# A change to a kernel

A Trainium2 kernel in raw Bass. Each change is traced through the code before it is run; then its result is given, and at the end why.

## The inputs

From the reference program:

~~~python
D_MODEL = 1024
BATCH = 1
SEQ = 512
DEPTH = 2
DEC_BATCH = 1
DEC_SEQ = 32
PAST_LEN = 256
CHUNK = 64
HEAD_DIM = 64
N_HEADS_A = 8
N_HEADS_B = 8
WIDTH_A = N_HEADS_A * HEAD_DIM
WIDTH_B = N_HEADS_B * HEAD_DIM
MIX_WIDTH = WIDTH_A + WIDTH_B
IDX_HEADS = 8
IDX_DIM = 64
TOPK_MAX = 256
Q_BLOCK = 128
N_BUCKETS = 32
T5_MAX_DISTANCE = 128
D_FF = 2816
CONV_WIDTH = 3
EPS = 1e-6
PROJ_SPLITS = (WIDTH_A, WIDTH_A, WIDTH_A, WIDTH_B, WIDTH_B, WIDTH_B, IDX_HEADS * IDX_DIM, IDX_DIM, IDX_HEADS)
PROJ_WIDTH = 3 * WIDTH_A + 3 * WIDTH_B + IDX_HEADS * IDX_DIM + IDX_DIM + IDX_HEADS
kernel_name = "hybrid_stickbreaking_dsa_convffn_step"
_drawn_inputs = setup_inputs
def setup_inputs(seed: int = 0) -> dict:
    key = jax.random.key(seed)
    ks = jax.random.split(key, 20)
    f32 = jnp.float32
    nrm = lambda k, shape, s=1.0: jax.random.normal(k, shape, f32) * s
    return {
        "x_prompt": nrm(ks[0], (BATCH, SEQ, D_MODEL)),
        "x_sample": nrm(ks[1], (DEC_BATCH, DEC_SEQ, D_MODEL)),
        "cache_a_k": nrm(ks[2], (DEPTH, DEC_BATCH, PAST_LEN, N_HEADS_A, HEAD_DIM)),
        "cache_a_v": nrm(ks[3], (DEPTH, DEC_BATCH, PAST_LEN, N_HEADS_A, HEAD_DIM)),
        "cache_b_k": nrm(ks[4], (DEPTH, DEC_BATCH, PAST_LEN, N_HEADS_B, HEAD_DIM)),
        "cache_b_v": nrm(ks[5], (DEPTH, DEC_BATCH, PAST_LEN, N_HEADS_B, HEAD_DIM)),
        "cache_idx_k": nrm(ks[6], (DEPTH, DEC_BATCH, PAST_LEN, IDX_DIM)),
        "state_ffn_conv": nrm(ks[7], (DEPTH, DEC_BATCH, CONV_WIDTH - 1, 2 * D_FF)),
        "rel_bias": nrm(ks[8], (N_BUCKETS, N_HEADS_B), 0.5),
        "norm1": 1.0 + nrm(ks[9], (DEPTH, D_MODEL), 0.01),
        "w_in": nrm(ks[10], (DEPTH, D_MODEL, PROJ_WIDTH), D_MODEL ** -0.5),
        "q_norm": 1.0 + nrm(ks[11], (DEPTH, HEAD_DIM), 0.01),
        "k_norm": 1.0 + nrm(ks[12], (DEPTH, HEAD_DIM), 0.01),
        "w_out": nrm(ks[13], (DEPTH, MIX_WIDTH, D_MODEL), MIX_WIDTH ** -0.5),
        "norm2": 1.0 + nrm(ks[14], (DEPTH, D_MODEL), 0.01),
        "w_up": nrm(ks[15], (DEPTH, D_MODEL, 2 * D_FF), D_MODEL ** -0.5),
        "conv_w": nrm(ks[16], (DEPTH, CONV_WIDTH, 2 * D_FF), CONV_WIDTH ** -0.5),
        "conv_b": nrm(ks[17], (DEPTH, 2 * D_FF), 0.01),
        "w_down": nrm(ks[18], (DEPTH, D_FF, D_MODEL), D_FF ** -0.5),
    }
def setup_inputs(seed=0):
    import zlib
    import numpy as np
    out = dict(_drawn_inputs(seed))
    spreads = {}
    factors = {'q_norm': 8.0, 'k_norm': 6.074, 'norm2': 3.924, 'conv_b': 4.445}
    for name, (base, spread) in spreads.items():
        noise = np.random.default_rng([zlib.crc32(name.encode()), seed]).standard_normal(out[name].shape)
        drawn = base * np.exp(spread * noise) if base else spread * noise
        out[name] = __import__('jax').numpy.asarray(drawn.astype(out[name].dtype))
    for name, factor in factors.items():
        out[name] = (out[name] * factor).astype(out[name].dtype)
    return out
~~~

## The kernel

This version passes the check below. Parts that the changes do not touch are left out, as marked.

~~~python
from contextlib import ExitStack
import math
import numpy as np
import concourse.bass as bass
from concourse import mybir
F32 = mybir.dt.float32
F32R = mybir.dt.float32r
BF16 = mybir.dt.bfloat16
ALU = mybir.AluOpType
ACT = mybir.ActivationFunctionType
P = 128
DM, SEQ, DEPTH, DEC, PAST = 1024, 512, 2, 32, 256
CHUNK, HD, NH, IDX_HEADS = 64, 64, 8, 8
DFF = 2816
EPS = 1e-6
N_BUCKETS, T5_MAX = 32, 128
TOK = SEQ + DEC
HALF = TOK // 2
KT = DM // P
PAIRS = NH // 2
QB = SEQ // P
KS = PAST + DEC
SKB = 3
TOPK_P = min(256, SEQ // 4)
TOPK_S = min(256, (PAST + DEC) // 4)
FT = DFF // P
PARTS = [8, 8, FT - 16]
UFT = 2 * FT
BIG = float(2.0 ** 100)
OUTSIDE = -3.0e38
TAKEN = -3.35e38
TAKEN_MAX = -3.2e38
AHEAD = KT - 2
X_CHUNKS = 4
LINE = 640
REL0 = 511
ZCAP = 40.0
COLS = [SEQ - c * P for c in range(QB)]
WOFF = [sum((b + 1) * P for b in range(c)) for c in range(QB + 1)]
def t5_bucket_of(rel):
    half, exact = N_BUCKETS // 2, N_BUCKETS // 4
    base = half if rel > 0 else 0
    n = abs(rel)
    if n < exact:
        return base + n
    large = exact + int(np.float32(np.log(np.float32(n / exact)) / np.float32(math.log(T5_MAX / exact)))
                        * np.float32(half - exact))
    return base + min(large, half - 1)
def constants():
    k, q = np.arange(P)[:, None], np.arange(P)[None, :]
    ident = (k == q)
    f = np.stack([ident, np.ones((P, P)), (k // HD == q // HD)]).astype(np.float32)
    neg = np.stack([-(k >= q).astype(np.float32), -np.ones((P, P))]).astype(np.float32)
    rep = (k % DEC == q % DEC) & (k < DEC)
    b = np.stack([ident, np.where(k >= q, -BIG, 0.0), rep]).astype(np.float32)
    hot = np.zeros((N_BUCKETS, LINE), np.float32)
    for r in range(LINE):
        hot[t5_bucket_of(r - REL0), r] = 1.0
    return f, neg, b, hot
class Events:
    def __init__(self, sem, keys, by=1):
        by_layer = keys if isinstance(keys, dict) else {l: keys for l in range(DEPTH)}
        self.sem = sem
        self.nth = {}
        for l in range(DEPTH):
            for k in by_layer[l]:
                assert (l, k) not in self.nth
                self.nth[(l, k)] = (len(self.nth) + 1) * by
        self.total = len(self.nth) * by
    def at(self, layer, key):
        return self.nth[(layer, key)]
    def last(self, layer, key):
        return self.nth[(layer - 1, key)]
def product(kind, i):
    return [("G", kind, i, 0), ("G", kind, i, 1)]
B_TILES = [(2 * p + e, b) for p in range(PAIRS) for b in range(QB) for e in range(2)] + [("s", 0), ("s", 1)]
# ... lines 77 to 80 left out
    def take():
        half = halves.pop(0)
        if half[3] == 1:
            leave.append(("E", *half[1:3]))
        return [half]
    def left():
        unit = leave.pop(0)
        if unit[1] in ("ak", "bv"):
            turn.append(("T", *unit[1:]))
        return [unit]
    def turned():
        return [turn.pop(0)] if turn else []
# ... lines 93 to 106 left out
def b_phase():
    n = len(B_TILES) // 2
    first, half, after = ({j: [] for j in range(n + 1)} for _ in range(3))
    for q in range(PAIRS - 1):
        p, j = q + 1, QB * q
        k = product("bk", p)
        first[j] += [("BR", j)]
        half[j] += (k[0:1] if q else []) + [("N", "bq", p), ("Y", "bq", p)]
        first[j + 1] += [("M", "bq", p), ("W", "bq", p), ("BR", j + 1)]
        half[j + 1] += [k[1], ("E", "bk", p)]
        after[j + 1] += [("S", "bk", p)]
        first[j + 2] += [("N", "bk", p), ("BR", j + 2), ("Y", "bk", p), ("M", "bk", p), ("W", "bk", p)]
        first[j + 3] += [("T", "bk", p - 1), ("BR", j + 3)]
        if p < PAIRS - 1:
            later = product("bq", p + 1)
            half[j + 2] += [later[0]]
            half[j + 3] += [later[1], ("E", "bq", p + 1)]
            after[j + 3] += [("S", "bq", p + 1)]
    last = QB * (PAIRS - 1)
    value = product("bv", PAIRS - 1)
    half[last - 2] += [value[0]]
    half[last] += [value[1], ("E", "bv", PAIRS - 1)]
    first[last + 1] += [("T", "bk", PAIRS - 1), ("T", "bv", PAIRS - 1)]
    half[last + 2] += [("G", "wo", 0, 0)]
    half[last + 4] += [("G", "wo", 1, 0)]
    for j in range(last, n):
        first[j] += [("BR", j)]
    for j in (0, 4, 4, 8, 8):
        first[j] += [("TOPK", 1)]
    for j in (3, 3, 7, 7):
        after[j] += [("TOPK", 1)]
    for p, j in enumerate((1, 1, 5, 9)):
        after[j] += [("QS", p)]
    for j in range(KT // 2):
        after[(9, 11, 11, 12)[j]] += [("O", j)]
    s = []
    for j in range(n + 1):
        if j < n:
            s += [("BL", j), ("BX", 2 * j), ("BX", 2 * j + 1)]
        s += first[j] + half[j]
        if j >= 2 and B_TILES[2 * j - 4][1] == QB - 1:
            s += [("BV", (j - 2) // QB)]
        if j:
            s += [("BT", 2 * j - 2), ("BT", 2 * j - 1)]
        s += after[j]
    s += [("BV", "s")]
    return s
def layer_steps(l):
    halves = product("ik", 0)
    norm = [("R", 1), ("Y", "R", 1), ("M", "R", 1), ("E", "ik", 0)]
    s = [("LK", "i"), halves[0], halves[1], ("LG",)]
    first, second = product("iq", 0), product("iq", 1)
# ... lines 159 to 175 left out
    for st in a_phase():
        s.append(st)
        if l == 0 and st[0] == "AX" and st[1] < 2:
            s += [("strip", 2 * st[1]), ("strip", 2 * st[1] + 1)] + [("sbias", 4 * st[1] + i) for i in range(4)]
        if st == ("AP", NH - 1):
            s += [("strip", h) for h in range(NH // 2, NH)]
    s += b_phase()
    s += [("O", j) for j in range(KT // 2, KT)]
    s += [("G", "wo", 0, 1), ("E", "wo", 0), ("X", 2, 0), ("G", "wo", 1, 1), ("E", "wo", 1), ("X", 2, 1)]
    for m in range(2, KT):
        s += product("wo", m) + [("E", "wo", m), ("X", 2, m)]
    f = 0
    for part, n in enumerate(PARTS):
        for j in range(n):
            if f + j == 0:
# ... lines 191 to 197 left out
        last = part == len(PARTS) - 1
# ... lines 199 to 215 left out
def schedule():
    bodies = [layer_steps(l) for l in range(DEPTH)]
    units = [st[1:3] for st in bodies[0] if st[0] == "G" and st[3] == 1]
# ... lines 219 to 227 left out
        for st in body:
# ... lines 229 to 237 left out
    return units, out
def ring_before(i, n, slots, total=None):
    if i >= slots:
        return True, i - slots
    return False, max(j for j in range(n) if j % slots == i % slots)
def trunk(nc, io, out):
    units, steps = schedule()
    NU = len(units)
    unit_no = {u: n for n, u in enumerate(units)}
    RAW, SPLIT = 2, 2
    def of_layers(wanted, name=lambda st: st):
        return {l: [name(st) for at, st in steps if at == l and wanted(st)] for l in range(DEPTH)}
# ... lines 250 to 256 left out
        early = ("G", "iq", 1)
# ... lines 258 to 270 left out
    with ctx:
        def sb(name, shape, dt=F32):
            return ctx.enter_context(nc.sbuf_tensor(name, shape, dt))
        def sem(name):
            return ctx.enter_context(nc.semaphore(name))
# ... lines 276 to 278 left out
        with ExitStack() as early:
            def eb(name, shape, dt=F32):
                return early.enter_context(nc.sbuf_tensor(name, shape, dt))
# ... lines 282 to 284 left out
        with ExitStack() as pro:
            x_nat = pro.enter_context(nc.sbuf_tensor("x_nat", [P, QB, DM], F32))
            xs_nat = pro.enter_context(nc.sbuf_tensor("xs_nat", [DEC, DM], F32))
        act_hi = sb("act_hi", [P, PARTS[0], TOK], F32R)
        act_lo = sb("act_lo", [P, PARTS[0], TOK], F32R)
        strip = sb("strip", [P, NH, SEQ])
        bias_s = sb("bias_s", [P, 2, KS])
        raw = sb("raw", [P, RAW, KT, P])
        w_hi = sb("w_hi", [P, SPLIT, KT, P], F32R)
        w_lo = sb("w_lo", [P, SPLIT, KT, P], F32R)
        q_t = sb("q_t", [P, 2, TOK])
        k_t = sb("k_t", [P, 2, TOK])
        ik_t = sb("ik_t", [P, TOK])
        iks_t = sb("iks_t", [P, KS])
        q_smp = sb("q_smp", [P, PAIRS, 2, DEC])
        ks_t = {"a": sb("ksa_t", [P, PAIRS, KS]), "b": sb("ksb_t", [P, PAIRS, KS])}
        vs_nat = {"a": sb("vsa", [P, SKB, NH * HD]), "b": sb("vsb", [P, SKB, NH * HD])}
        cache = sb("cache", [P, 2, NH * HD])
# ... lines 303 to 311 left out
        with ExitStack() as same:
            work = same.enter_context(nc.sbuf_tensor("work", [P, WOFF[QB]], F32))
# ... lines 314 to 336 left out
        U = TOK + 4
# ... lines 338 to 342 left out
        g_ps = [ctx.enter_context(nc.psum_tensor(f"g_ps{i}", [P, 2, 512], F32)) for i in range(2)]
        a_pair = [ctx.enter_context(nc.psum_tensor(f"a_ps{i}", [P, 2, 512], F32)) for i in range(2)]
        a_ps = [a_pair[i // 2][:, i % 2, :] for i in range(4)]
        slots = g_ps + a_pair
        def gslot(l, key):
            return slots[slot_of[(l, key)]]
        line_dram = nc.dram_tensor("bias_line", (NH, LINE), F32, kind="Internal").ap()
        turns_dram = nc.dram_tensor("bias_turns", (NH, P, LINE), F32, kind="Internal").ap()
        def ev(name, keys, by=1):
            return Events(sem(name), keys, by)
        def loaded_at(n):
            return 16 * (n // RAW + 1)
        loaded = [sem(f"loaded{i}") for i in range(RAW)]
        hi_done = sem("hi_done")
        lo_done = sem("lo_done")
        g_full = ev("g_full", ends)
        g_free = [ev(f"g_free{i}", {l: [key for at, key in slot_uses[i] if at == l] for l in range(DEPTH)}) for i in range(4)]
        par_in = ev("par_in", ["p"], 16 * 5)
        gains_in = ev("gains_in", ["g"], 32)
        cache_in = {k: ev("cache_in_" + k, ["k"], 32 if k == "i" else 16) for k in "abi"}
        vcache_in = {k: ev("vcache_in_" + k, ["v"], 16) for k in "ab"}
        x_keys = of_layers(lambda st: st[0] == "X")
# ... lines 365 to 377 left out
        t_done = ev("t_done", of_layers(lambda st: st[0] == "T"))
        rows_out = ev("rows_out", [("ik",)] + [(n, p) for n in ("ak", "bk") for p in range(PAIRS)], 32)
        v_out = ev("v_out", ["a", "b"], 48)
        ikdup = ev("ikdup", ["i"], 32)
        kc_done = ev("kc_done", ["i", "a", "b"])
        IB = QB + 1
        itiles = [(p, b, e) for p in range(PAIRS) for b in range(1, IB) for e in range(2)]
        def score_of(b):
            if b == QB:
                return score[0:DEC, WOFF[QB] - P:]
            return score[:, WOFF[b] - P:WOFF[b + 1] - P]
# ... lines 389 to 404 left out
        o_out = ev("o_out", [("a", p) for p in range(PAIRS)] + [("a", "s")] + [("b", p) for p in range(PAIRS)] + [("b", "s")])
        btiles = B_TILES
        bl_full = ev("bl_full", btiles)
        b_max = ev("b_max", btiles)
        b_exp = ev("b_exp", btiles)
        b_rcp = ev("b_rcp", list(range(len(btiles) // 2)))
        b_nrm = ev("b_nrm", btiles)
        bt_full = ev("bt_full", btiles)
        bt_out = ev("bt_out", btiles)
        o_hi = ev("o_hi", list(range(KT)))
        o_split = ev("o_split", list(range(KT)))
        c_tap = ev("c_tap", [(n, f) for f in range(FT) for n in ("ua", "ug")])
        c_done = ev("c_done", [(n, f) for f in range(FT) for n in ("ua", "ug")])
        silu = ev("silu", list(range(FT)))
        a_prod = ev("a_prod", list(range(FT)))
        a_hi = ev("a_hi", list(range(FT)))
        a_lo = ev("a_lo", list(range(FT)))
# ... lines 422 to 445 left out
        def gview(l, key, parts=P):
            return gslot(l, key)[0:parts, :, 0:HALF]
        def halves(ap):
            return ap.rearrange("p (a b) -> p a b", a=2)
        def unit_shape(n):
            kind, i = units[n]
            if kind == "ik":
                return KT, HD + IDX_HEADS
            if kind == "wd":
                return PARTS[i // KT], P
            return KT, P
        def unit_source(l, n):
# ... lines 458 to 468 left out
            else:
                W = NH * HD
# ... lines 471 to 476 left out
        def q_slot(kind, p):
            return q_use.index((kind, p)) % 2
        def k_slot(kind, p):
            return k_use.index((kind, p)) % 2
        def swap_of(kind, p):
            return strip[:, NH // 2 + (q_slot(kind, p) if kind == "aq" else 2 + k_slot(kind, p)), :]
        def rows_source(kind, p):
            if kind in ("av", "bv"):
                return (nraw, vb)[p % 2][:]
            return k_t[:, k_slot(kind, p), :]
        def z_view(c):
            bank, off = [(0, 0), (1, 0), (2, 0), (1, COLS[1])][c]
            return a_ps[bank][:, off:off + COLS[c]]
        def w_view(t, c):
            off = [0, 512, 1024, 512 + COLS[1]][c]
            return t[:, off:off + COLS[c]]
        ZB = [(0, 512), (512, 512), (1024, 256)]
        SPLIT_W = [512, COLS[1], 256]
        sp_hi = act_hi[:, PAIRS:KT, :].rearrange("p a b -> p (a b)")
        def relu_of(i):
            return prob[:, i % 4, :]
        def a_wts(h, j):
            o, w = ZB[j]
            if h % 2 == 0:
                return wts[:, o:o + w]
            return prob[:, j, 0:w]
        def bt_bank(i):
            t = btiles[i]
            if t[0] != "s" and t[1] < 2:
                return a_ps[2][:, (i % 2) * 256:(i % 2) * 256 + 256]
            return a_ps[2 + i % 2]
        def pair_weights(w, e, c):
            if w == "b":
                return w_view((wts, work)[e], c)
            bank, off = [(0, 0), (1, 0), (2, 0), (1, COLS[1])][c]
            return a_wts(e, bank)[:, off:off + COLS[c]]
        def prob_f(j):
            return prob[:].rearrange("p a b -> p (a b)")[:, 0:TOK] if j % 2 == 0 else nraw[:]
        def norm_raw(kind):
            return nraw[:] if kind == "bq" else o_t[:, KT - 1, :]
        sq_keys = [st for l, st in steps if st[0] == "S" and l == 0]
        def sq_slot(key):
            return sq[:, sq_keys.index(key) % 2, :]
        def x_high(act, which, j):
            act.activation(prob_f(j), x_t[:, j, :], ACT.Copy, scale=gains[:, which - 1, j:j + 1])
            act.drain()
            act.activation(h_hi[:, j, :], prob_f(j), ACT.Copy).then_inc(xg_done.sem, 1)
        def squares(dve, j):
            part, total = sq[:, 0, :], sq[:, 1, :]
            if j == 0:
                dve.tensor_tensor(total, x_t[:, 0, :], x_t[:, 0, :], ALU.mult)
            else:
                dve.tensor_tensor(part, x_t[:, j, :], x_t[:, j, :], ALU.mult)
                dve.drain()
                dve.tensor_tensor(total, total, part, ALU.add)
            dve.drain()
            if j == KT - 1:
                dve.sem_inc(sqx_done.sem, 1)
        def x_low(pool, j):
            pool.tensor_tensor(h_lo[:, j, :], prob_f(j), h_hi[:, j, :].bitcast(F32), ALU.subtract).then_inc(x_split.sem, 1)
        def norm_width(kind):
            return DM if kind == "R" else HD
        def total_of(l, key):
            return a_pair[0][:, :, 0:HALF] if key[0] == "R" else gview(l, ("N", *key))
        def freed(eng, l, key):
            eng.sem_inc(g_free[slot_of[(l, key)]].sem, 1)
        row_keys = [k for l, k in rows_out.nth if l == 0]
        def prev_rows(eng, l, kind, p):
            i = row_keys.index((kind, p) if kind != "ik" else ("ik",))
            if i:
                eng.wait_ge(rows_out.sem, rows_out.at(l, row_keys[i - 1]))
            else:
                if l:
                    eng.wait_ge(tail_out.sem, tail_out.last(l, "t"))
        def idx_blocks(half):
            return (range(1, 3), range(3, IB))[half]
        def idx_shape(b):
            return (b * P, (b + 1) * P, P) if b < QB else (SEQ, KS, DEC)
        def b_width(t):
            return KS if t[0] == "s" else (t[1] + 1) * P
        o_keys = [k for l, k in o_full.nth if l == 0]
        def o_high(j):
            return act_lo[:, (j + KT // 2) % KT, :]
        def f_place(f):
            part = 0
            while f >= PARTS[part]:
                f -= PARTS[part]
                part += 1
            return part, f
        def idle_products(pe, bank, n):
            for _ in range(n):
                pe.matmul(bank[:, HALF:512], ident_b, cb[:].rearrange("p a b -> p (a b)")[:, 0:512 - HALF], start=False, stop=False, skip_group_check=True)
        def v_product(pe, l, w, p):
            if w == "b" or p == 0:
                pe.wait_ge(t_done.sem, t_done.at(l, ("T", w + "v", p if w == "b" else PAIRS - 1)))
            key = o_keys[o_keys.index((w, p)) - 1]
            if o_keys.index((w, p)):
                pe.wait_ge(o_out.sem, o_out.at(l, key))
            for c in range(QB):
                for e in range(2):
                    d = slice(e * HD, (e + 1) * HD)
                    mm = pe.matmul(a_ps[3][d, c * P:SEQ], v_nat[:, c, p * P + e * HD:p * P + (e + 1) * HD], pair_weights(w, e, c),
                                   start=(c == 0), stop=(c == QB - 1), skip_group_check=True)
            mm.then_inc(o_full.sem, 1)
        def sample_values(pe, w, at):
            for p in range(PAIRS):
                for kb in range(SKB):
                    r = P if kb < 2 else DEC
                    for e in range(2):
                        o = at(p, kb) + e * DEC
                        mm = pe.matmul(a_ps[3][e * HD:(e + 1) * HD, p * DEC:(p + 1) * DEC], vs_nat[w][0:r, kb, p * P + e * HD:p * P + (e + 1) * HD],
                                       wts[0:r, o:o + DEC], start=(kb == 0), stop=(kb == SKB - 1), skip_group_check=True)
            return mm
        def user_done(eng, l, kind, p):
            def w(e, key):
                eng.wait_ge(e.sem, e.at(l, key))
# ... lines 593 to 604 left out
        def q_free(eng, l, kind, p):
            same, m = ring_before(q_use.index((kind, p)), len(q_use), 2)
            if same or l:
                user_done(eng, l if same else l - 1, *q_use[m])
        def k_free(eng, l, kind, p):
            same, m = ring_before(k_use.index((kind, p)), len(k_use), 2)
            if same or l:
                user_done(eng, l if same else l - 1, *k_use[m])
        def topk_rounds(dve, l):
            prompt = [(P, score_of(b), excl[:, WOFF[b]:WOFF[b + 1]]) for b in range(1, QB)]
            sample = [(DEC, score_of(QB), excl_s[:])]
            if l:
                dve.wait_ge(bl_full.sem, bl_full.last(l, ("s", 1)))
            for b in range(1, QB):
                dve.memset(score_of(b)[0:CHUNK, b * P + CHUNK:(b + 1) * P], OUTSIDE)
# ... lines 620 to 635 left out
        def o_evac(dve, l, w, h):
            dve.wait_ge(o_full.sem, o_full.at(l, (w, h)))
            if (w, h) == ("a", 0):
                if l:
                    dve.wait_ge(g_full.sem, g_full.last(l, ("G", "wd", 3 * KT - 1)))
            t0 = 0 if w == "a" else PAIRS
            if h == "s":
                dve.tensor_copy(o_t[:, t0:t0 + PAIRS, SEQ:TOK], a_ps[3][:, 0:PAIRS * DEC].rearrange("p (t q) -> p t q", t=PAIRS))
            else:
                dve.tensor_copy(o_t[:, t0 + h, 0:SEQ], a_ps[3])
            dve.drain()
            dve.sem_inc(o_out.sem, 1)
        block = ctx.enter_context(nc.Block())
        @block.sync
        def _(sp):
# ... lines 651 to 653 left out
            for l, st in steps:
# ... lines 655 to 698 left out
                    sp.wait_ge(xg_done.sem, xg_done.at(l, ("X", 1, KT - 1)))
# ... lines 700 to 703 left out
                elif k == "LK":
# ... lines 705 to 721 left out
                    if l:
                        sp.wait_ge(o_out.sem, o_out.last(l, (w, "s")))
                    src = io["cache_a_v" if w == "a" else "cache_b_v"][l][0].rearrange("(t p) h d -> p t (h d)", p=P)
                    sp.dma_start(vs_nat[w][:, 0:2, :], src).then_inc(vcache_in[w].sem, 16)
                elif k == "E" and st[1] == "ik":
                    sp.wait_ge(e_done.sem, e_done.at(l, st))
                    sp.dma_start(ik_t[HD:P, :], ik_t[0:HD, :]).then_inc(ikdup.sem, 16)
                    sp.dma_start(iks_t[HD:P, PAST:KS], ik_t[0:HD, SEQ:TOK]).then_inc(ikdup.sem, 16)
                elif k == "G" and st[1] in ("aq", "ak") and st[3] == 1:
                    kind, p = st[1], st[2]
                    sp.wait_ge(e_done.sem, e_done.at(l, ("E", kind, p)))
# ... lines 733 to 740 left out
                elif k == "T":
# ... lines 742 to 750 left out
                    elif p == PAIRS - 1:
                        for t in range(2):
                            sp.dma_start(out["p_" + kind][l].rearrange("(t p) d -> p t d", p=P)[:, 2 * t:2 * t + 2, :], v_nat[:, 2 * t:2 * t + 2, :]).then_inc(v_out.sem, 16)
                        sp.dma_start(out["s_" + kind][l], vs_nat[kind[0]][0:DEC, 2, :]).then_inc(v_out.sem, 16)
                elif k == "tail":
                    sp.wait_ge(tail_nat_done.sem, tail_nat_done.at(l, "t"))
# ... lines 757 to 763 left out
        def _(act):
# ... lines 765 to 770 left out
            for l, st in steps:
                k = st[0]
                if k == "C":
                    n = st[1]
                    kt, c = unit_shape(n % NU)
                    act.wait_ge(loaded[n % RAW], loaded_at(n))
                    if n >= SPLIT:
                        before = n - SPLIT
                        act.wait_ge(g_full.sem, g_full.at(before // NU, ("G", *units[before % NU])))
                    act.activation(w_hi[:, n % SPLIT, 0:kt, 0:c], raw[:, n % RAW, 0:kt, 0:c], ACT.Copy).then_inc(hi_done, 1)
                elif k == "X":
                    _, which, j = st
                    i = x_order.index((l, st))
                    if which == 1 and l == 0:
                        act.wait_ge(pro_free, j + 1)
                    elif which == 1:
# ... lines 787 to 789 left out
                        act.wait_ge(g_full.sem, g_full.last(l, ("G", "ug", FT - 1)))
                    else:
                        act.wait_ge(gains_in.sem, gains_in.at(l, "g"))
                        act.wait_ge(x_new.sem, x_new.at(l, ("wo", j)))
                        act.wait_ge(g_full.sem, g_full.at(l, ("G", "bk", PAIRS - 1)))
                    if i >= 2:
                        act.wait_ge(x_split.sem, x_split.at(*x_order[i - 2]))
                    x_high(act, which, j)
                elif k == "line":
                    act.wait_ge(pro_lined, 1)
                    act.activation(line_sb.rearrange("p (a b) -> p a b", a=2), a_pair[0][0:NH, :, 0:LINE // 2], ACT.Copy).then_inc(pro_bias, 1)
                elif k == "SX":
                    j = st[1]
# ... lines 803 to 809 left out
                    act.wait_ge(e_done.sem, e_done.at(l, ("E", st[1], st[2])))
# ... lines 811 to 829 left out
                elif k == "T":
# ... lines 831 to 833 left out
                    if kind in ("av", "bv"):
                        cols = slice(p * P, (p + 1) * P)
                        if p == 0 and kind == "av":
                            if l:
                                act.wait_ge(g_full.sem, g_full.last(l, ("G", "wd", 3 * KT - 1)))
                            if l:
                                act.wait_ge(v_out.sem, v_out.last(l, "b"))
                        if kind == "bv":
                            act.wait_ge(o_full.sem, o_full.at(l, ("a", p)))
                            act.wait_ge(v_out.sem, v_out.at(l, "a"))
                        act.activation(v_nat[:, :, cols], g[:, 0, :].rearrange("p (t c) -> p t c", t=QB), ACT.Copy)
                        if p == 0:
# ... lines 846 to 882 left out
                elif k == "AP":
                    h = st[1]
                    for j in (1, 2, 0):
                        o, w = ZB[j][0], SPLIT_W[j]
                        act.wait_ge(a_sp.sem, a_sp.at(l, (h, j)))
                        if h == 0 and j == 1:
                            if l:
                                act.wait_ge(g_full.sem, g_full.last(l, ("G", "wd", 3 * KT - 1)))
                        act.activation(sp_hi[:, o:o + w], work[:, o:o + w], ACT.Copy).then_inc(s_hi.sem, 1)
                elif k == "AX":
                    h = st[1]
# ... lines 894 to 919 left out
                elif k == "BT":
# ... lines 921 to 924 left out
                    if t[0] == "s":
                        act.activation(wts[:, t[1] * 384:t[1] * 384 + 256], src[:, 0:256], ACT.Copy)
                        act.activation(wts[0:DEC, t[1] * 384 + 256:t[1] * 384 + 384], src[0:DEC, 256:384], ACT.Copy).then_inc(bt_out.sem, 1)
                    else:
                        b = t[1]
# ... lines 930 to 932 left out
                        ins = act.activation(dst, src[:, 0:n * P].rearrange("p (c q) -> p c q", q=P), ACT.Copy)
                        if b == QB - 1:
                            ins = act.activation(w_view(dest, b), src[:, b * P:(b + 1) * P], ACT.Copy)
                        ins.then_inc(bt_out.sem, 1)
                elif k == "O":
                    j = st[1]
                    act.wait_ge(o_out.sem, o_out.at(l, ("a" if j < PAIRS else "b", "s")))
                    if j == 0:
                        act.wait_ge(tk_done.sem, tk_done.at(l, "s"))
                    if j == PAIRS:
                        act.wait_ge(v_out.sem, v_out.at(l, "b"))
                    act.activation(o_high(j), o_t[:, j, :], ACT.Copy).then_inc(o_hi.sem, 1)
                elif k == "QS":
                    pair = st[1]
                    act.wait_ge(r_done.sem, r_done.at(l, ("bq", pair)))
                    act.wait_ge(o_full.sem, o_full.at(l, ("a", "s")))
                    for e in range(2):
                        r = slice(e * HD, (e + 1) * HD)
                        act.activation(q_smp[r, pair, e, :], q_t[r, q_slot("bq", pair), SEQ:TOK], ACT.Copy)
# ... lines 952 to 964 left out
                elif k == "F":
# ... lines 966 to 975 left out
                    if j == 0:
                        if part:
                            act.wait_ge(g_full.sem, g_full.at(l, ("G", "wd", part * KT - 1)))
                        else:
                            act.wait_ge(g_full.sem, g_full.at(l, ("G", "wo", KT - 1)))
                    for lo, src in ((0, cbuf["ua"][:, 0:SEQ]), (SEQ, cbuf["ua"][:, SEQ + 2:U - 2])):
                        ins = act.activation(act_hi[:, j, lo:lo + (SEQ if lo == 0 else DEC)], src, ACT.Copy)
# ... lines 983 to 1002 left out
        def _(pe):
# ... lines 1004 to 1013 left out
            for l, st in steps:
                k = st[0]
                if st[:3] in used:
                    g = gslot(l, st[:3])
                    if not (k == "G" and st[3] == 1):
# ... lines 1019 to 1024 left out
                        elif slot == 3 and first:
                            pe.wait_ge(o_out.sem, o_out.at(l, ("b", "s")))
                            pe.wait_ge(bt_out.sem, bt_out.at(l, ("s", 1)))
                        elif slot == 3 and turn == 0:
                            pe.wait_ge(sqx_added, KT)
                        elif turn:
                            pe.wait_ge(g_free[slot].sem, g_free[slot].at(*mine[turn - 1]))
                if k == "G":
                    n = unit_no[(st[1], st[2])]
                    kind, i = units[n]
                    kt, c = unit_shape(n)
                    s = (l * NU + n) % SPLIT
                    if st[3] == 0:
                        pe.wait_ge(lo_done, l * NU + n + 1)
                    elif (kind, i) == ("wo", 0):
                        idle_products(pe, g[:, 0, :], 12)
                    for j in range(st[3] * kt // 2, (st[3] + 1) * kt // 2):
                        xh, xl = h_hi[:, j, :], h_lo[:, j, :]
                        if kind == "ik":
                            pe.wait_ge(x_split.sem, x_split.at(l, ("X", 1, j)))
                        if (kind, i) == ("ua", 0):
                            pe.wait_ge(x_split.sem, x_split.at(l, ("X", 2, j)))
                        if kind == "wd":
                            xh, xl = act_hi[:, j, :], act_lo[:, j, :]
                            if i % KT == 0:
                                pe.wait_ge(a_lo.sem, a_lo.at(l, sum(PARTS[:i // KT]) + j))
                        if kind == "wo":
                            xh, xl = o_high(j), act_hi[:, j, :]
                            if i < 2:
                                pe.wait_ge(o_split.sem, o_split.at(l, j))
                        for a in range(2):
                            mov = slice(a * HALF, (a + 1) * HALF)
                            pe.matmul(g[0:c, a, 0:HALF], w_hi[:, s, j, 0:c], xh[:, mov], start=(j == 0), stop=False)
                            pe.matmul(g[0:c, a, 0:HALF], w_hi[:, s, j, 0:c], xl[:, mov], start=False, stop=False)
                        for a in range(2):
                            mov = slice(a * HALF, (a + 1) * HALF)
                            mm = pe.matmul(g[0:c, a, 0:HALF], w_lo[:, s, j, 0:c], xh[:, mov], start=False, stop=(j == kt - 1))
                    if st[3] == 1:
                        mm.then_inc(g_full.sem, 1)
                elif k == "line":
                    pe.wait_ge(v_done.sem, v_done.at(l, ("R", 1)))
                    pe.wait_ge(pro_hot, 32)
                    for i in range(2):
                        mm = pe.matmul(a_ps[i][0:NH, 0:LINE // 2], wts[0:N_BUCKETS, 0:NH], work[0:N_BUCKETS, i * LINE // 2:(i + 1) * LINE // 2], start=True, stop=True)
                    mm.then_inc(pro_lined, 1)
                elif k == "par":
# ... lines 1071 to 1104 left out
                elif k == "T":
# ... lines 1106 to 1109 left out
                        pe.wait_ge(e_done.sem, e_done.at(l, ("E", kind, p)))
                    c = HD + IDX_HEADS if kind == "ik" else P
                    src = rows_source(kind, p)[0:c]
                    for t in range(QB):
                        pe.transpose(g[:, 0, t * P:t * P + c], src[:, t * P:(t + 1) * P], ident[0:c, 0:c])
                    pe.transpose(g[0:DEC, 1, 0:c], src[:, SEQ:TOK], ident[0:c, 0:c]).then_inc(g_full.sem, 1)
                elif k == "tail":
                    pe.wait_ge(a_hi.sem, a_hi.at(l, FT - 1))
# ... lines 1118 to 1120 left out
                elif k == "IDX":
                    p = st[1]
                    pe.wait_ge(e_done.sem, e_done.at(l, ("E", "iq", p)))
                    if st[1:] == (0, 0):
                        pe.wait_ge(ikdup.sem, ikdup.at(l, "i"))
                        pe.wait_ge(kc_done.sem, kc_done.at(l, "i"))
                        if l:
                            pe.wait_ge(o_out.sem, o_out.last(l, ("b", "s")))
                        pe.wait_ge(v_done.sem, v_done.at(l, ("R", 1)))
                        if l:
                            pe.wait_ge(g_free[3].sem, g_free[3].last(l, slot_last[(3, l - 1)]))
                        else:
                            pe.wait_ge(g_free[3].sem, g_free[3].at(l, ("G", "iq", 1)))
# ... lines 1134 to 1146 left out
                    pe.wait_ge(e_done.sem, e_done.at(l, ("E", "ak", p)))
# ... lines 1148 to 1283 left out
        def _(dve):
# ... lines 1285 to 1293 left out
            for l, st in steps:
# ... lines 1295 to 1383 left out
                    dve.wait_ge(g_full.sem, g_full.at(l, ("G", kind, p)))
# ... lines 1385 to 1401 left out
                            dve.wait_ge(x_split.sem, x_split.at(l, ("X", 1, KT - 1)))
# ... lines 1403 to 1406 left out
                        dve.tensor_tensor(halves(dst), gview(l, ("G", kind, p), c), halves(rstd[0:c, :]), ALU.mult)
# ... lines 1408 to 1410 left out
                            dve.tensor_tensor(halves(ik_t[0:HD, :]), gview(l, ("G", kind, p), HD), halves(rstd[0:HD, :]), ALU.mult)
# ... lines 1412 to 1418 left out
                            dve.wait_ge(sq_done.sem, sq_done.at(l, sq_keys[sq_keys.index(("S", kind, p)) - 1]))
# ... lines 1420 to 1470 left out
                                    dve.wait_ge(g_full.sem, g_full.last(l, ("G", "wd", 3 * KT - 1)))
# ... lines 1472 to 1482 left out
                elif k == "AZ":
# ... lines 1484 to 1490 left out
                    for j in (1, 2, 0):
                        o, w = ZB[j]
                        dve.tensor_scalar(work[:, o:o + w], a_ps[j][:, 0:w], ZCAP, None, ALU.min).then_inc(a_min.sem, 1)
                elif k == "AP":
                    h = st[1]
# ... lines 1496 to 1499 left out
                    dve.wait_ge(s_hi.sem, s_hi.at(l, (h, 0)))
                    dve.tensor_tensor(sp_lo[:, 0:SPLIT_W[0]], work[:, 0:SPLIT_W[0]], sp_hi[:, 0:SPLIT_W[0]].bitcast(F32), ALU.subtract).then_inc(s_lo0.sem, 1)
                elif k == "ASZ":
                    dve.wait_ge(az_full.sem, az_full.at(l, "s"))
                    dve.wait_ge(as_full.sem, as_full.at(l, NH - 1))
                    views = ((P, 0, 512, a_ps[0]), (DEC, 512, 256, a_ps[1]))
                    for j, (r, o, w, z) in enumerate(views):
                        dve.tensor_scalar(work[0:r, o:o + w], z[0:r, 0:w], ZCAP, None, ALU.min).then_inc(a_min.sem, 1)
                elif k == "ASP":
                    views = ((P, 0, 512, a_ps[0]), (DEC, 512, 256, a_ps[1]))
# ... lines 1510 to 1516 left out
                elif k == "BL":
# ... lines 1518 to 1521 left out
                    for i in (2 * st[1], 2 * st[1] + 1):
                        t = btiles[i]
                        w = b_width(t)
                        dve.wait_ge(bl_full.sem, bl_full.at(l, t))
                        if i >= 4:
                            dve.wait_ge(bt_full.sem, bt_full.at(l, btiles[i - 4]))
                        else:
                            dve.wait_ge(x_split.sem, x_split.at(l, ("X", 1, KT - 1)))
# ... lines 1530 to 1533 left out
                        dve.drain()
                        dve.tensor_scalar(stat[:, i % 4, 1:2], stat[:, i % 4, 0:1], -1.0, None, ALU.mult).then_inc(b_max.sem, 1)
                elif k == "BR":
                    j = st[1]
# ... lines 1538 to 1540 left out
                elif k == "BV":
                    o_evac(dve, l, "b", st[1])
                elif k == "O":
                    j = st[1]
                    dve.wait_ge(o_hi.sem, o_hi.at(l, j))
                    dve.tensor_tensor(act_hi[:, j, :], o_t[:, j, :], o_high(j).bitcast(F32), ALU.subtract).then_inc(o_split.sem, 1)
        @block.gpsimd
        def _(pool):
            for l, st in steps:
                k = st[0]
                if k == "C":
                    n = st[1]
                    kt, c = unit_shape(n % NU)
                    pool.wait_ge(hi_done, n + 1)
                    s = n % SPLIT
                    pool.tensor_tensor(w_lo[:, s, 0:kt, 0:c], raw[:, n % RAW, 0:kt, 0:c], w_hi[:, s, 0:kt, 0:c].bitcast(F32), ALU.subtract).then_inc(lo_done, 1)
                elif k == "X":
                    pool.wait_ge(xg_done.sem, xg_done.at(l, st))
                    x_low(pool, st[2])
                elif k == "AP":
                    h = st[1]
                    for j in (1, 2):
                        o, w = ZB[j][0], SPLIT_W[j]
                        pool.wait_ge(s_hi.sem, s_hi.at(l, (h, j)))
                        pool.tensor_tensor(sp_lo[:, o:o + w], work[:, o:o + w], sp_hi[:, o:o + w].bitcast(F32), ALU.subtract).then_inc(s_lo.sem, 1)
                elif k == "BR":
                    pool.wait_ge(b_rcp.sem, b_rcp.at(l, st[1]))
                    for i in (2 * st[1], 2 * st[1] + 1):
                        w = b_width(btiles[i])
                        pool.tensor_scalar(prob[:, i % 4, 0:w], prob[:, i % 4, 0:w], stat[:, i % 4, 3:4], 1.0, ALU.mult, ALU.mult).then_inc(b_nrm.sem, 1)
_OUT = [("y_p", (1, SEQ, DM)), ("y_s", (1, DEC, DM)),
        ("p_ak", (DEPTH, 1, SEQ, NH, HD)), ("p_av", (DEPTH, 1, SEQ, NH, HD)),
# ... lines 1573 to 1577 left out
def kernel(**inputs):
# ... lines 1579 to 1590 left out
    for name, a in data.items():
        arrays["in_" + name] = a
        io[name] = nc.dram_tensor("in_" + name, a.shape, mybir.dt.from_np(a.dtype), kind="ExternalInput").ap()
    out = {}
    for name, shape in _OUT:
        ap = nc.dram_tensor("out_" + name, shape, F32, kind="ExternalOutput").ap()
# ... lines 1597 to 1607 left out
~~~

## The check

Each version is built for the chip and then run in the instruction-level simulator with its race detector on. The run must end, and the outputs must be finite and agree with the reference within bounds. A version can fail by a data race, a semaphore race, a deadlock, NaN or inf, wrong values, a read of memory that it has not written, or a refusal by the build. The simulator fills memory that was never written with NaN and refuses most reads of bytes that still belong to an earlier tile.

## Change 1, to the kernel above

~~~diff
--- before.py
+++ after.py
@@ -128,7 +128,8 @@
     half[last] += [value[1], ("E", "bv", PAIRS - 1)]
     first[last + 1] += [("T", "bk", PAIRS - 1), ("T", "bv", PAIRS - 1)]
     half[last + 2] += [("G", "wo", 0, 0)]
-    half[last + 4] += [("G", "wo", 1, 0)]
+    half[last + 4] += [("G", "wo", 1, 0)] + [("OP", j) for j in range(KT // 2, KT - 1)]
+    after[last + 4] += [("C1", "wo", 2), ("C1", "wo", 3), ("WP", 0, KT // 2), ("WP", 0, KT // 2 + 1)]
     for j in range(last, n):
         first[j] += [("BR", j)]
     for j in (0, 4, 4, 8, 8):
@@ -149,7 +150,7 @@
         if j:
             s += [("BT", 2 * j - 2), ("BT", 2 * j - 1)]
         s += after[j]
-    s += [("BV", "s")]
+    s += [("WP", 0, KT - 2), ("OP", KT - 1), ("BV", "s"), ("OS",), ("WP", 0, KT - 1)] + [("WP", 1, j) for j in range(KT // 2, KT // 2 + 2)]
     return s
 def layer_steps(l):
     halves = product("ik", 0)
@@ -180,8 +181,7 @@
         if st == ("AP", NH - 1):
             s += [("strip", h) for h in range(NH // 2, NH)]
     s += b_phase()
-    s += [("O", j) for j in range(KT // 2, KT)]
-    s += [("G", "wo", 0, 1), ("E", "wo", 0), ("X", 2, 0), ("G", "wo", 1, 1), ("E", "wo", 1), ("X", 2, 1)]
+    s += [("G", "wo", 0, 1), ("E", "wo", 0), ("X", 2, 0)] + [("WP", 1, j) for j in range(KT // 2 + 2, KT)] + [("G", "wo", 1, 1), ("E", "wo", 1), ("X", 2, 1)]
     for m in range(2, KT):
         s += product("wo", m) + [("E", "wo", m), ("X", 2, m)]
     f = 0
@@ -355,6 +355,10 @@
         loaded = [sem(f"loaded{i}") for i in range(RAW)]
         hi_done = sem("hi_done")
         lo_done = sem("lo_done")
+        halved = [("wo", 2), ("wo", 3)]
+        hi_half = ev("hi_half", halved)
+        lo_half = ev("lo_half", halved)
+        wo_half = ev("wo_half", [0, 1])
         g_full = ev("g_full", ends)
         g_free = [ev(f"g_free{i}", {l: [key for at, key in slot_uses[i] if at == l] for l in range(DEPTH)}) for i in range(4)]
         par_in = ev("par_in", ["p"], 16 * 5)
@@ -411,8 +415,12 @@
         b_nrm = ev("b_nrm", btiles)
         bt_full = ev("bt_full", btiles)
         bt_out = ev("bt_out", btiles)
-        o_hi = ev("o_hi", list(range(KT)))
-        o_split = ev("o_split", list(range(KT)))
+        o_hi = ev("o_hi", list(range(KT // 2)))
+        o_split = ev("o_split", list(range(KT // 2)))
+        op_hi = ev("op_hi", list(range(KT // 2, KT)))
+        op_split = ev("op_split", list(range(KT // 2, KT)))
+        os_hi = ev("os_hi", ["s"])
+        os_split = ev("os_split", ["s"])
         c_tap = ev("c_tap", [(n, f) for f in range(FT) for n in ("ua", "ug")])
         c_done = ev("c_done", [(n, f) for f in range(FT) for n in ("ua", "ug")])
         silu = ev("silu", list(range(FT)))
@@ -557,6 +565,15 @@
         o_keys = [k for l, k in o_full.nth if l == 0]
         def o_high(j):
             return act_lo[:, (j + KT // 2) % KT, :]
+        def o_smp(t, high):
+            return act_lo[:, 0:KT // 2, SEQ:TOK] if high else t[:, KT // 2:KT, SEQ:TOK]
+        def late_tiles(n):
+            kt = unit_shape(n % NU)[0]
+            return kt // 2 if units[n % NU] in halved else 0
+        def w_part(t, ring, n, half):
+            kt, c = unit_shape(n % NU)
+            ks = slice(0, kt // 2) if half else slice(late_tiles(n), kt)
+            return t[:, n % ring, ks, 0:c]
         def f_place(f):
             part = 0
             while f >= PARTS[part]:
@@ -777,7 +794,12 @@
                     if n >= SPLIT:
                         before = n - SPLIT
                         act.wait_ge(g_full.sem, g_full.at(before // NU, ("G", *units[before % NU])))
-                    act.activation(w_hi[:, n % SPLIT, 0:kt, 0:c], raw[:, n % RAW, 0:kt, 0:c], ACT.Copy).then_inc(hi_done, 1)
+                    act.activation(w_part(w_hi, SPLIT, n, False), w_part(raw, RAW, n, False), ACT.Copy).then_inc(hi_done, 1)
+                elif k == "C1":
+                    n = l * NU + unit_no[st[1:]]
+                    act.wait_ge(loaded[n % RAW], loaded_at(n))
+                    act.wait_ge(wo_half.sem, wo_half.at(l, st[2] - SPLIT))
+                    act.activation(w_part(w_hi, SPLIT, n, True), w_part(raw, RAW, n, True), ACT.Copy).then_inc(hi_half.sem, 1)
                 elif k == "X":
                     _, which, j = st
                     i = x_order.index((l, st))
@@ -936,12 +958,17 @@
                         ins.then_inc(bt_out.sem, 1)
                 elif k == "O":
                     j = st[1]
-                    act.wait_ge(o_out.sem, o_out.at(l, ("a" if j < PAIRS else "b", "s")))
+                    act.wait_ge(o_out.sem, o_out.at(l, ("a", "s")))
                     if j == 0:
                         act.wait_ge(tk_done.sem, tk_done.at(l, "s"))
-                    if j == PAIRS:
-                        act.wait_ge(v_out.sem, v_out.at(l, "b"))
                     act.activation(o_high(j), o_t[:, j, :], ACT.Copy).then_inc(o_hi.sem, 1)
+                elif k == "OP":
+                    j = st[1]
+                    act.wait_ge(o_out.sem, o_out.at(l, ("b", j - PAIRS)))
+                    act.activation(o_high(j)[:, 0:SEQ], o_t[:, j, 0:SEQ], ACT.Copy).then_inc(op_hi.sem, 1)
+                elif k == "OS":
+                    act.wait_ge(o_out.sem, o_out.at(l, ("b", "s")))
+                    act.activation(o_smp(None, True), o_smp(o_t, False), ACT.Copy).then_inc(os_hi.sem, 1)
                 elif k == "QS":
                     pair = st[1]
                     act.wait_ge(r_done.sem, r_done.at(l, ("bq", pair)))
@@ -1034,10 +1061,13 @@
                     kind, i = units[n]
                     kt, c = unit_shape(n)
                     s = (l * NU + n) % SPLIT
-                    if st[3] == 0:
+                    if st[3] == 0 and (kind, i) in halved:
+                        pe.wait_ge(lo_half.sem, lo_half.at(l, (kind, i)))
+                    elif st[3] == 0 or (kind, i) in halved:
                         pe.wait_ge(lo_done, l * NU + n + 1)
-                    elif (kind, i) == ("wo", 0):
-                        idle_products(pe, g[:, 0, :], 12)
+                    early = kind == "wo" and i < 2
+                    if early and st[3] == 1:
+                        pe.wait_ge(os_split.sem, os_split.at(l, "s"))
                     for j in range(st[3] * kt // 2, (st[3] + 1) * kt // 2):
                         xh, xl = h_hi[:, j, :], h_lo[:, j, :]
                         if kind == "ik":
@@ -1050,17 +1080,29 @@
                                 pe.wait_ge(a_lo.sem, a_lo.at(l, sum(PARTS[:i // KT]) + j))
                         if kind == "wo":
                             xh, xl = o_high(j), act_hi[:, j, :]
-                            if i < 2:
+                            if i < 2 and j < KT // 2:
                                 pe.wait_ge(o_split.sem, o_split.at(l, j))
-                        for a in range(2):
+                        sides = (1,) if early and st[3] == 1 else (0, 1)
+                        for a in sides:
                             mov = slice(a * HALF, (a + 1) * HALF)
                             pe.matmul(g[0:c, a, 0:HALF], w_hi[:, s, j, 0:c], xh[:, mov], start=(j == 0), stop=False)
                             pe.matmul(g[0:c, a, 0:HALF], w_hi[:, s, j, 0:c], xl[:, mov], start=False, stop=False)
-                        for a in range(2):
+                        for a in sides:
                             mov = slice(a * HALF, (a + 1) * HALF)
                             mm = pe.matmul(g[0:c, a, 0:HALF], w_lo[:, s, j, 0:c], xh[:, mov], start=False, stop=(j == kt - 1))
                     if st[3] == 1:
                         mm.then_inc(g_full.sem, 1)
+                    elif early:
+                        mm.then_inc(wo_half.sem, 1)
+                elif k == "WP":
+                    i, j = st[1], st[2]
+                    s = (l * NU + unit_no[("wo", i)]) % SPLIT
+                    z = gslot(l, ("G", "wo", i))[:, 0, 0:HALF]
+                    xh, xl = o_high(j)[:, 0:HALF], act_hi[:, j, 0:HALF]
+                    pe.wait_ge(op_split.sem, op_split.at(l, j))
+                    pe.matmul(z, w_hi[:, s, j, 0:P], xh, start=False, stop=False)
+                    pe.matmul(z, w_hi[:, s, j, 0:P], xl, start=False, stop=False)
+                    pe.matmul(z, w_lo[:, s, j, 0:P], xh, start=False, stop=(j == KT - 1))
                 elif k == "line":
                     pe.wait_ge(v_done.sem, v_done.at(l, ("R", 1)))
                     pe.wait_ge(pro_hot, 32)
@@ -1544,6 +1586,15 @@
                     j = st[1]
                     dve.wait_ge(o_hi.sem, o_hi.at(l, j))
                     dve.tensor_tensor(act_hi[:, j, :], o_t[:, j, :], o_high(j).bitcast(F32), ALU.subtract).then_inc(o_split.sem, 1)
+                elif k == "OP":
+                    j = st[1]
+                    dve.wait_ge(op_hi.sem, op_hi.at(l, j))
+                    if j == PAIRS:
+                        dve.wait_ge(v_out.sem, v_out.at(l, "b"))
+                    dve.tensor_tensor(act_hi[:, j, 0:SEQ], o_t[:, j, 0:SEQ], o_high(j)[:, 0:SEQ].bitcast(F32), ALU.subtract).then_inc(op_split.sem, 1)
+                elif k == "OS":
+                    dve.wait_ge(os_hi.sem, os_hi.at(l, "s"))
+                    dve.tensor_tensor(o_smp(act_hi, False), o_smp(o_t, False), o_smp(None, True).bitcast(F32), ALU.subtract).then_inc(os_split.sem, 1)
         @block.gpsimd
         def _(pool):
             for l, st in steps:
@@ -1553,7 +1604,11 @@
                     kt, c = unit_shape(n % NU)
                     pool.wait_ge(hi_done, n + 1)
                     s = n % SPLIT
-                    pool.tensor_tensor(w_lo[:, s, 0:kt, 0:c], raw[:, n % RAW, 0:kt, 0:c], w_hi[:, s, 0:kt, 0:c].bitcast(F32), ALU.subtract).then_inc(lo_done, 1)
+                    pool.tensor_tensor(w_part(w_lo, SPLIT, n, False), w_part(raw, RAW, n, False), w_part(w_hi, SPLIT, n, False).bitcast(F32), ALU.subtract).then_inc(lo_done, 1)
+                elif k == "C1":
+                    n = l * NU + unit_no[st[1:]]
+                    pool.wait_ge(hi_half.sem, hi_half.at(l, st[1:]))
+                    pool.tensor_tensor(w_part(w_lo, SPLIT, n, True), w_part(raw, RAW, n, True), w_part(w_hi, SPLIT, n, True).bitcast(F32), ALU.subtract).then_inc(lo_half.sem, 1)
                 elif k == "X":
                     pool.wait_ge(xg_done.sem, xg_done.at(l, st))
                     x_low(pool, st[2])
~~~

### Trace

1. Hunks in order.
 - `b_phase`: adds `OP` 4..6 after `("G","wo",1,0)` and puts `C1` and `WP` in `after[last + 4]`. The tail becomes `WP 0 6, OP 7, BV s, OS, WP 0 7, WP 1 4, WP 1 5`.
 - `layer_steps`: drops the late `O` steps and adds `WP 1 6` and `WP 1 7`.
 - Semaphores: seven new ones (`hi_half`, `lo_half`, `wo_half`, `op_hi`, `op_split`, `os_hi`, `os_split`). `o_hi` and `o_split` shrink to keys 0..3.
 - Helpers: `o_smp`, `late_tiles`, `w_part`.
 - ACT: split `C`, new `C1`, `OP`, `OS`. The `v_out` wait leaves ACT.
 - PE: half-unit waits, `idle_products` removed, one-sided second half for wo 0 and wo 1, new `WP`.
 - DVE: `OP`, `OS`, with the `v_out` wait. Pool: split `C`, `C1`.

2. Step positions. `B_TILES` has 34 entries, so `n = 17`, and `last = 12`. The new first items fall at j = 16, which is the sample pair. `BV p` is issued when tile 2j-4 has block 3: 2j-4 = 8p+6, so j = 4p+5, giving 5, 9, 13, 17. `OP` 4..6 need `("b",0..2)`, issued by j = 13. `OP` 7 needs `("b",3)`, issued at j = 17 and listed before the tail's `OP 7`. No `OP` waits on a later `BV`.

3. Can the tail deadlock?
 - PE order: G wo 1,0; BT 30,31; WP 0,4; WP 0,5; BV 3; BT 32,33; WP 0,6; BV s; WP 0,7; WP 1,4; WP 1,5.
 - ACT order: OP 4,5,6; BT; C1 wo 2; C1 wo 3; BT; OP 7; OS.
 - DVE order: OP 4,5,6; BV 3; OP 7; BV s; OS.
 - PE's WP 0,4 needs DVE `op_split` 4. That needs ACT `op_hi` 4, which needs `o_out` ("b",0), long past. ACT's C1 needs `wo_half` from PE halves issued earlier.
 - OP 7 needs only BV 3. DVE's BV s needs PE's sample product, which sits after WP 0,6 and needs `op_split` 6, earlier on DVE. OS needs BV s. WP 0,7 needs OP 7. Every edge points back.
 - DVE also waits on `v_out` "b", fed by a DMA after `T bv 3` at j = 13, which is earlier too.

4. Events. `op_hi` and `op_split` are incremented in order 4,5,6,7 in both layers, matching `list(range(KT // 2, KT))`. `wo_half` rises at G wo 0,0 and then G wo 1,0, matching [0, 1]. `hi_half` and `lo_half` rise for wo 2 then wo 3, and `st[1:]` is exactly `("wo", 2)`. Remaining `O` steps are 0..3, matching four keys. Each of these has one incrementing engine. A hidden wait using `o_split` key 4 or above would raise, but none is printed.

5. Does `C1` overwrite live weights? wo 2 shares `w_hi` slot n % 2 with wo 0. `late_tiles` is 4, so `C1` takes k 0..3 and `C` takes 4..7.
 - On PE, k 0..3 of wo 0 are read only by G wo 0,0, whose last `mm` increments `wo_half`. The Trainium skill says matmuls complete in program order, so that increment covers the half.
 - WP reads only j = 4..7, overwritten by `C`, which still waits for `g_full` of wo 0. That comes from G wo 0,1, after all WP 0.
 - wo 3 against wo 1 is the same, since WP 1 ends before G wo 1,1.

6. Does a reload of `raw` outrun `C1`? The reload lines are left out. `C` of wo 2 waits for `g_full` of wo 0, and G wo 0,1 is after `b_phase`, so `C1` precedes `C` in a schedule that progresses. Each Pool core handles its own partitions in order, so `lo_done` for the unit follows its `C1` read. ACT's `C1` read comes before `hi_half`, which Pool awaits. `C1` itself waits `loaded[n % RAW]`. `schedule` is partly left out, so the load's exact place is not judged.

7. Does PE read complete halves? For halved units, half 0 waits `lo_half` and half 1 waits `lo_done` at n+1. Other units wait `lo_done` at half 0 as before. For them `slice(late_tiles(n), kt)` is `slice(0, kt)`, so `ik` keeps 8 by 72.

8. PSUM groups for wo 0 and wo 1. The view is [P, 2, 512] fp32, so a = 0 and a = 1 are separate 2 KiB banks. G half 0 starts both at j = 0. WP adds j 4..7 to a = 0 with `start=False` and stops at j = 7. G half 1 uses `sides = (1,)` with j 4..7 and stops at 7. All eight k tiles reach both banks once, each with three products. `mm` is defined in the one-sided loop. WP's `st[:3]` is not a `("G", ...)` key, so it triggers no slot wait; the slot was claimed at half 0. Removing `idle_products` drops only writes to columns 272..511, outside `gview`.

9. Are the operand columns ready? WP reads columns 0..271, inside SEQ, and waits `op_split` j. G half 1 reads 272..543. All four `op_split` counts have been awaited by PE (WP 0,7 before G wo 0,1), and `os_split` covers columns 512..543. `o_high(4..7)` is `act_lo[0..3]`, and `o_smp` names `act_lo[:, 0:4, SEQ:TOK]` and tiles 4..7 of `o_t` and `act_hi`: same tile order. Shapes are [P, 4, 32] on all three, in SBUF, starting at partition 0. Units wo 2 onward run later on PE, so they inherit these waits.

10. Is `o_t` complete per pair? `o_evac` writes columns 0..511 of tile 4+h, drains, then increments `o_out`. `OP` reads only those columns. The sample columns come with ("b","s"), which `OS` awaits.

11. The earlier writes to `act_lo[0:3]` and `act_hi[4:7]`. The old `O` 4..7 waited for ("b","s") and ACT waited for `v_out` "b". Now ACT writes `act_lo[0]` without `v_out`, before BV 3 reads `v_nat`. Is `v_nat` there?
 - Its declaration is left out. `sp_hi` fills the first 1280 words of `act_hi[4:8]` per head while `v_nat` (2048 words) stays live across pairs, so it cannot be in `act_hi[4:8]`.
 - `O` 0..3 overwrite `act_hi[0:4]` and `act_lo[4:8]` from j = 9, before BV 2, so it is not there either.
 - `act_lo[0:4]` is not excluded. The `v_nat` write's wait for `wd` and the rotation in `o_high` would fit it, and then pair 3 would be lost.
 - The same `wd` wait also guards `o_t` in `o_evac`. That wait alone does not prove the alias. The place stays open on an unprinted line.

12. Later overwrites: `F` of part 0 waits `g_full` of wo 7, after every read of the o halves. Name scope: `early` becomes a PE local, assigned before use in the same branch; no printed PE line reads the outer name.

13. Weighing. No printed line gives a fault: counts, order, weight halves and accumulation all close. The riskiest new access is ACT's `OP` write of `act_lo[0..2]` before BV 3. Its data dependence closes at `o_out.at(l, ("b", j - PAIRS))`, and only an unseen alias of `v_nat` would turn it into a race with the output DMA or wrong values. The forecast is a pass, with that as the reserve.

Verdict before the run: it passes the check (chance of passing: 66 in 100).

### Result

The version failed with a data race.

~~~text
RaceCondition: Single-core race (core 0)
WRITE(act_lo) without proper synchronization with prior op READ(v_nat) that updates v_out to 64, but this WRITE only waited on v_out >= 48. The prior op is SDMA packets on HWDGE queue of SP (qSPDynamicHW) engines 0,1,2,3,4,5,6,7,8,9,10,11,12,13,14,15 (#117 on engine 0).
Prior Instruction I-260 :  SP DMACopy wait:S[t_done]>=17 out=[dt.float32@out_p_bv_set:[[512, 128], [65536, 2], [1, 512]]] in=[dt.float32@v_nat_set:[[2048, 128], [512, 2], [1, 512]]] queue=qSPDynamicHW mode=Copy oob_is_err=True cce_op=AluOpType.bypass single_packet=False ant_dge_precooked=True  update:S[v_out]+=16
Current Instruction I-1575 : ACT Activation wait:S[o_out]>=6 out=[dt.float32r@act_lo_set:[[4352, 128], [1, 512]]] in=[dt.float32@o_t_set+2176:[[4352, 128], [1, 512]], 0, 1, 0] func=ActivationFunctionType.Copy  update:S[op_hi]++1
~~~

## Trying a fix

Step 11's open alias is real: `act_lo[0]` overlaps `v_nat`. `o_out>=6` is `("b",0)`; `v_out` 48 is "a", and 64 adds the first `p_bv` DMA. `OP` needs `v_out` "b" and, against PE's `v_nat` reads, `("b",3)`. That wait requires `OP` and `WP` after `BV 3`.

~~~diff
--- before.py
+++ after.py
@@ -129,6 +129,6 @@
     first[last + 1] += [("T", "bk", PAIRS - 1), ("T", "bv", PAIRS - 1)]
     half[last + 2] += [("G", "wo", 0, 0)]
-    half[last + 4] += [("G", "wo", 1, 0)] + [("OP", j) for j in range(KT // 2, KT - 1)]
-    after[last + 4] += [("C1", "wo", 2), ("C1", "wo", 3), ("WP", 0, KT // 2), ("WP", 0, KT // 2 + 1)]
+    half[last + 4] += [("G", "wo", 1, 0)]
+    after[last + 4] += [("C1", "wo", 2), ("C1", "wo", 3)]
     for j in range(last, n):
         first[j] += [("BR", j)]
@@ -151,5 +151,6 @@
             s += [("BT", 2 * j - 2), ("BT", 2 * j - 1)]
         s += after[j]
-    s += [("WP", 0, KT - 2), ("OP", KT - 1), ("BV", "s"), ("OS",), ("WP", 0, KT - 1)] + [("WP", 1, j) for j in range(KT // 2, KT // 2 + 2)]
+    s += [("OP", j) for j in range(KT // 2, KT)] + [("WP", 0, j) for j in range(KT // 2, KT - 1)]
+    s += [("BV", "s"), ("OS",), ("WP", 0, KT - 1)] + [("WP", 1, j) for j in range(KT // 2, KT // 2 + 2)]
     return s
 def layer_steps(l):
@@ -965,5 +966,7 @@
                 elif k == "OP":
                     j = st[1]
-                    act.wait_ge(o_out.sem, o_out.at(l, ("b", j - PAIRS)))
+                    act.wait_ge(o_out.sem, o_out.at(l, ("b", PAIRS - 1)))
+                    if j == PAIRS:
+                        act.wait_ge(v_out.sem, v_out.at(l, "b"))
                     act.activation(o_high(j)[:, 0:SEQ], o_t[:, j, 0:SEQ], ACT.Copy).then_inc(op_hi.sem, 1)
                 elif k == "OS":
@@ -1590,6 +1593,4 @@
                     j = st[1]
                     dve.wait_ge(op_hi.sem, op_hi.at(l, j))
-                    if j == PAIRS:
-                        dve.wait_ge(v_out.sem, v_out.at(l, "b"))
                     dve.tensor_tensor(act_hi[:, j, 0:SEQ], o_t[:, j, 0:SEQ], o_high(j)[:, 0:SEQ].bitcast(F32), ALU.subtract).then_inc(op_split.sem, 1)
                 elif k == "OS":
~~~

Before its first write to `act_lo[0:4]`, ACT now waits for all three output DMAs and for the evacuation of `BV 3`, which follows the last PE read of `v_nat`. `OP` and `WP` follow `BV 3` in every queue, so no wait points forward. Event counts and the accumulation order per bank are unchanged. The remaining risk is a second fault behind this one, chiefly the `raw` reload on unprinted lines and the `C1` placement. Chance of passing: 80 in 100.

The patched version passed the check.

The pass confirms that the reported race is gone and that the reordered tail ends with correct values; the patched version was not run on a chip. The patch cures the fault. It gives up the early `OP` 4..6, `WP` 0,4 and `WP` 0,5 ahead of `BV` 3; `C1` stays early. The report itself calls for the wait on `v_out`. The unprinted placement of `v_nat` leaves open how far the overlap reaches, and neither wait was run alone, so the need for the wait on ("b",3), and with it for the move behind `BV` 3, is not proven.

## Why change 1 failed

A write must be ordered after every earlier read of its bytes, whatever name the reader used. A wait on the written value's input does not by itself show this. Before the change ACT held both guards: `("b", "s")`, later than the pair 3 product, and `v_out` "b".

A chip is exposed too. The Trainium skill says only a DMA's full completion count shows that its transfer is done.

The trace in hindsight. Step 11 went wrong. It noted "Now ACT writes `act_lo[0]` without `v_out`", then left the place "open on an unprinted line". The removed lines point to the answer. Under `if j == PAIRS:` ACT waited for `v_out` "b" directly before `act.activation(o_high(j), o_t[:, j, :], ACT.Copy)`, whose only write is `act_lo[:, 0, :]`. A wait for output DMAs there most likely means that those DMAs read the bytes about to be written, and the "b" DMAs read mainly `v_nat`. Step 11 named that wait but did not use it as evidence; it weighed only the `wd` wait and the rotation in `o_high`.

Step 3 treated the moved wait only as a deadlock edge and never asked whether DVE was now too late. Step 13 closed the riskiest access by its input, `o_out`, which does not show that every earlier reader of the destination is done, and kept the alias only as a reserve. A small slip in step 11: `sp_hi` receives 512 + 384 + 256 = 1152 words across a span of 1280; it does not fill 1280.

To carry over. When a change moves a wait to another engine, find the writes the old wait held back and check that each, at its new place, is still ordered after every earlier read of its bytes, aliased names included.
